# A change to a kernel

A Trainium2 kernel in raw Bass. Each change is traced through the code before it is run; then its result is given, and at the end why.

## The inputs

From the reference program:

~~~python
D_MODEL = 1024
BATCH = 1
SEQ = 512
DEPTH = 2
DEC_BATCH = 8
DEC_SEQ = 1
PAST_LEN = 512
PAGE_SIZE = 128
N_EVEN = (DEPTH + 1) // 2
N_ODD = DEPTH // 2
RMS_EPS = 1e-6
NEG = -1e30
HEAD_DIM = 64
A_HEADS = 8
A_WIDTH = A_HEADS * HEAD_DIM
A_BRANCHES = ((128, 1), (512, 4), (2048, 16))
A_MAX_WINDOW = 2048
A_KEYS = 128
A_BLOCK = 128
POOL_WINDOWS = (2, 4, 8, 16)
POOL_GROUPS = 4
POOL_WIDTH = D_MODEL - A_WIDTH
POOL_GROUP_DIM = POOL_WIDTH // POOL_GROUPS
POOL_HIST = max(POOL_WINDOWS) - 1
EVEN_IN = 3 * A_WIDTH + POOL_WIDTH
EVEN_MIX = A_WIDTH + POOL_WIDTH
GDN_HEADS = 8
GDN_DK = 128
GDN_DV = 128
GDN_QK = GDN_HEADS * GDN_DK
GDN_VW = GDN_HEADS * GDN_DV
GDN_CONV_CH = 2 * GDN_QK + GDN_VW
CONV_WIDTH = 4
GDN_CHUNK = 64
ODD_IN = GDN_CONV_CH + GDN_VW + 2 * GDN_HEADS
FFN_HIDDEN = -(-8 * D_MODEL // (3 * 256)) * 256
kernel_name = 'hybrid_dilated_pool_gdn_decoder_step'
F32 = jnp.float32
~~~

The reference program's inputs, by name, type and shape:

~~~text
x_prompt: float32 [1, 512, 1024]
x_sample: float32 [8, 1, 1024]
state_a_k: float32 [1, 8, 512, 8, 64]
state_a_v: float32 [1, 8, 512, 8, 64]
state_pool: float32 [1, 8, 15, 512]
state_conv: float32 [1, 8, 3, 3072]
state_gdn: float32 [1, 8, 8, 128, 128]
norm_mix: float32 [2, 1024]
norm_ffn: float32 [2, 1024]
w_in_a: float32 [1, 1024, 2048]
w_out_a: float32 [1, 1024, 1024]
w_pool: float32 [1, 4, 128, 128]
pool_scale: float32 [1, 512]
w_in_c: float32 [1, 1024, 4112]
w_conv_c: float32 [1, 4, 3072]
a_log_c: float32 [1, 8]
dt_bias_c: float32 [1, 8]
norm_out_c: float32 [1, 128]
w_out_c: float32 [1, 1024, 1024]
w_ffn_gate: float32 [2, 1024, 2816]
w_ffn_up: float32 [2, 1024, 2816]
w_ffn_down: float32 [2, 2816, 1024]
norm_final: float32 [1024]
~~~

## The kernel

This version passes the check below. Parts that the changes do not touch are left out, as marked.

~~~python
import math
from contextlib import ExitStack
import concourse.bass as bass
import numpy as np
from concourse import mybir
F32 = mybir.dt.float32
F32R = mybir.dt.float32r
ALU = mybir.AluOpType
ACT = mybir.ActivationFunctionType
AX = mybir.AxisListType
P = 128
D_MODEL = 1024
SEQ = 512
NS = 8
T = SEQ + NS
TH = T // 2
KD = D_MODEL // P
HEADS = 8
HD = 64
A_W = HEADS * HD
PAST = 512
POOL_HIST = 15
POOL_WINDOWS = (2, 4, 8, 16)
QB = SEQ // P
# ... lines 25 to 28 left out
CONV = 4
# ... lines 30 to 35 left out
KEYS_B = 96
KEYS = KEYS_A + KEYS_B + 1
# ... lines 38 to 40 left out
N_FFN = 2 * FT + KD * len(PARTS)
# ... lines 42 to 45 left out
N_ALL = N_FFN1 + N_FFN
BLOCK = KD * P
IN_A_TILES = [12, 13, 14, 15, 0, 4, 1, 5, 2, 6, 3, 7, 8, 9, 10, 11]
N_V = 12
C_ID = 0
C_ONE = C_ID + P
C_COL = C_ONE + P
# ... lines 53 to 110 left out
class Steps:
    def __init__(self, sem, names):
        self.sem, self.names, self.n = sem, {x: n for n, x in enumerate(names)}, 0
        assert len(self.names) == len(names)
    def at(self, name, turn=0):
        return turn * len(self.names) + self.names[name] + 1
    def all(self, turn=1):
        return turn * len(self.names)
    def done(self, name, instruction):
        assert self.names[name] == self.n % len(self.names), (name, self.n)
        self.n += 1
        instruction.then_inc(self.sem, 1)
def build(nc, a, o):
    ctx = ExitStack()
    with ctx:
        def sem(name):
            return ctx.enter_context(nc.semaphore(name))
        def sb(name, cols, dt=F32, stack=ctx):
            shape = [P, *cols] if isinstance(cols, (list, tuple)) else [P, cols]
            return stack.enter_context(nc.sbuf_tensor(name, shape, dt))
        NL = len(LEVELS)
        xT = sb("xT", [KD, T])
# ... lines 133 to 135 left out
        rstd = sb("rstd", T)
        ssum = sb("ssum", T)
        sq = sb("sq", [2, T])
        w_raw = sb("w_raw", [2, BLOCK])
        w_hi = sb("w_hi", [2, BLOCK], F32R)
        w_lo = sb("w_lo", [2, BLOCK], F32R)
# ... lines 142 to 147 left out
        g_hi = sb("g_hi", [KD, T], F32R)
        g_lo = sb("g_lo", [KD, T], F32R)
# ... lines 150 to 155 left out
        with ExitStack() as s:
# ... lines 157 to 172 left out
            with ExitStack() as s1:
                bias = sb("bias", SEQ, F32, s1)
# ... lines 175 to 191 left out
        with ExitStack() as s:
# ... lines 193 to 203 left out
            with ExitStack() as s1:
# ... lines 205 to 211 left out
                ab = sb("ab", T, F32, s1)
# ... lines 213 to 248 left out
                    s_in = sb("s_in", [NS, P], F32, s2)
                    dvexp = sb("dvexp", [2, SEQ], F32R, s2)
                    kv_rows = sb("kv_rows", [2, P], F32R, s2)
        osq, ors = sq[:, 0], sq[:, 1]
        with ExitStack() as s:
            y_fin = sb("y_fin", [KD, T], F32, s)
            y_tok = sb("y_tok", [QB + 1, D_MODEL], F32, s)
            r_tok = sb("r_tok", 2 * (QB + 1), F32, s)
        acc = ctx.enter_context(nc.psum_tensor("acc", [P, 4, 512], F32))
        aux = ctx.enter_context(nc.psum_tensor("aux", [P, 4, 512], F32))
        def turned_bank(b):
            return acc[:, 2] if b % 2 else aux[:, 2]
        def halves(x):
            return x.rearrange("p (b t) -> p b t", b=2)
        def apart(engine):
            engine.nop()
# ... lines 265 to 275 left out
        def accv(slot):
            return acc[:, 2 * slot:2 * slot + 2, 0:TH]
        def auxv(pair):
            return aux[:, 2 * pair:2 * pair + 2, 0:TH]
# ... lines 280 to 285 left out
        def column(tensor, n):
            return tensor[:, n:n + 1] if isinstance(n, int) else tensor[:, bass.ds(n, 1)]
        w_even, t_odd = (tw[:, r * 2 * P:(r + 1) * 2 * P].rearrange("p (g m) -> p g m", m=P) for r in range(2))
        ident = const[:, C_ID:C_ID + P]
        ones = const[:, C_ONE:C_ONE + P]
        eps_col = const[:, C_COL:C_COL + 1]
# ... lines 292 to 302 left out
        w_hi_made, w_lo_made = sem("w_hi_made"), sem("w_lo_made")
        acc_full = sem("acc_full")
        acc_read = sem("acc_read")
        h_hi_made, h_lo_made, sq_made, ss_added = (sem(n) for n in ("h_hi_made", "h_lo_made", "sq_made", "ss_added"))
        ss_clear, ss_full, ln_made, rstd_made = (sem(n) for n in ("ss_clear", "ss_full", "ln_made", "rstd_made"))
# ... lines 308 to 315 left out
        y_stored = sem("y_stored")
        y_fin_made = sem("y_fin_made")
# ... lines 318 to 393 left out
        at = {e: Steps(sem(f"mix_{e}"), n) for e, n in
              {"pe": pe_att, "dve": dve_att, "act": act_att, "pool": pool_att}.items()}
        pre = {e: Steps(sem(f"pre_{e}"), n) for e, n in {
            "pe": ["chist0", "chist1", "ab", "rows_turned"],
            "act": ["wab_hi", "exp_a", "exp_sp", "ln_sp", "beta"],
            "dve": ["chist0", "chist1", "wab_lo", "prod0", "prod1", "sum1", "prod2", "sum2", "half_r", "ab", "signed", "abs", "sp", "g", "cum",
                    "rows_hi", "beta_lo", "cum_lo", "tokcols", "ncol"],
            "pool": ["wab_zero", "acol_zero", "sign_b", "sign_a", "wab_pad_b0", "wab_pad_a0", "wab_pad_b1", "wab_pad_a1", "rows_zero", "zc", "kv_zero"],
        }.items()}
# ... lines 403 to 407 left out
        }.items()}
# ... lines 409 to 418 left out
        }.items()}
        gb = {e: Steps(sem(f"heads_b_{e}"), n) for e, n in {
            "pe": ["v0", "o0", "s0"] + [f"{x}{c}" for c in range(1, QB) for x in ("ks", "v", "o", "s")] + ["dx", "dqk", "dk_turned", "dv_turned", "outer"],
            "act": [f"v{c}" for c in range(QB)] + ["oT"],
            "dve": ["s0", "r1", "s1", "r2", "s2", "r3", "s3", "dv", "dqk", "do", "d_rows", "dk_lo", "dv_lo", "dvexp", "s_new"],
            "pool": ["s_decayed"],
        }.items()}
# ... lines 426 to 433 stand in the diff
            w = w[k0 * P:(k0 + kt) * P, 0:cols or w.shape[1]]
            return w.rearrange("(k p) (c m) -> c p k m", p=P, m=P)
        block = ctx.enter_context(nc.Block())
        @block.sync
        def _(sp):
            def load(n, slot, src, kt=KD):
                if not isinstance(n, int) or n >= 2:
                    sp.wait_ge(w_lo_made, n - 1)
                sp.dma_start(w_raw[:, slot, 0:kt * P].rearrange("p (k m) -> p k m", m=P), src).then_inc(w_loaded[slot], 16)
# ... lines 443 to 450 left out
            def cached(dst, src, t, signal):
                keys = src[0, :, :, 2 * t:2 * t + 2].rearrange("b t h d -> t b (h d)")
# ... lines 453 to 536 left out
            def tail_turn(it, first, second, third):
# ... lines 538 to 550 left out
                for n, src in third:
                    load(n, n % 2, src)
# ... lines 553 to 560 left out
            with sp.Fori(1, GH // 2 - 1) as i:
# ... lines 562 to 564 left out
            turn(GH - 1, 1, ahead=[src for n, src in gates[:2]])
# ... lines 566 to 569 left out
            for n, src in outs:
                load(n, n % 2, src)
            sp.wait_ge(b_dve.sem, b_dve.at(f"s{QB - 1}", GH - 1))
            sp.dma_start(o["gdn_prompt"][0, 0][GH - 1], state[:]).then_inc(st_stored, 16)
            load(N_OUT_C + 2, 0, out_c[2])
            load(N_OUT_C + 3, 1, out_c[3])
            sp.wait_ge(b_dve.sem, b_dve.at("s_new", GH - 1))
            sp.dma_start(o["gdn_sample"][0].rearrange("b h k v -> h k b v")[GH - 1], s_in[:]).then_inc(s_stored, 16)
            with sp.Fori(2, KD // 2) as i:
# ... lines 579 to 592 stand in the diff
            sp.wait_ge(copied, 16 * (2 * NS + 2))
            sp.wait_ge(s_stored, 16 * GH)
            sp.wait_ge(st_stored, 16 * GH)
            sp.wait_ge(zr_stored, 32 * GH)
        @block.tensor
        def _(pe):
            def product(n, slot, kt, xh, xl, hi_at=None, lo_at=None):
                if not isinstance(n, int) or n >= 2:
                    pe.wait_ge(acc_read, n - 1)
                pe.wait_ge(w_hi_made, n + 1)
                for part, (w, x, ready) in enumerate(((w_hi, xh, hi_at), (w_hi, xl, lo_at), (w_lo, xh, None))):
                    if part == 2:
                        pe.wait_ge(w_lo_made, n + 1)
                    for k in range(kt):
                        if ready:
                            pe.wait_ge(*ready(k))
                        for b in range(2):
                            last = nc.tensor.matmul(acc[:, 2 * slot + b, 0:TH], w[:, slot, k * P:(k + 1) * P],
# ... lines 611 to 616 stand in the diff
                    mm = nc.tensor.matmul(aux[:, b, 0:TH], ones, ssum[:, b * TH:(b + 1) * TH], start=True, stop=True)
                mm.then_inc(ss_full, 1)
            def normed(k):
                return {"hi_at": lambda kt: (h_hi_made, KD * k + kt + 1), "lo_at": lambda kt: (h_lo_made, KD * k + kt + 1)}
            def ffn(k, base, g_base):
                product(base, 0, KD, h_hi, h_lo, **normed(k))
                norm_sum(k)
                product(base + 1, 1, KD, h_hi, h_lo)
                for part, kt in enumerate(PARTS):
                    with pe.Fori(0 if part else 1, kt) as i:
# ... lines 627 to 635 stand in the diff
            pe.wait_ge(const_in, 16)
            pe.wait_ge(par_in, 32)
            nc.tensor.transpose(aux[:, 3, 0:45], par_rows[0:45, 0], ident[0:45, 0:45])
            U.done("par", nc.tensor.transpose(aux[:, 3, 64:64 + 96], par_rows[0:96, 1], ident[0:96, 0:96]))
            pe.wait_ge(xs_in, 16)
            for m in range(KD):
                tr = nc.tensor.transpose(aux[:, 2, m * NS:(m + 1) * NS], xs_tok[0:NS, m * P:(m + 1) * P], ident[0:NS, 0:NS])
            U.done("xs", tr)
            for m in range(KD):
                if m >= 2:
                    pe.wait_ge(up["dve"].sem, up["dve"].at(f"x{m - 2}"))
                for b in range(QB):
                    if m == 0:
                        pe.wait_ge(x_in[b], 16)
                    tr = nc.tensor.transpose(aux[:, m % 2, b * P:(b + 1) * P], x_tok[:, b, m * P:(m + 1) * P], ident)
                U.done(f"x{m}", tr)
            pe.wait_ge(up["dve"].sem, up["dve"].at(f"x{KD - 1}"))
            A, dve_at, act_at = at["pe"], at["dve"], at["act"]
            def turn_v(t):
                pe.wait_ge(acc_read, N_V + t + 1)
                if t:
                    pe.wait_ge(dve_at.sem, dve_at.at("dec_sel0" if t == 1 else f"dec_lo{t - 1}"))
                for b in range(QB):
                    tr = nc.tensor.transpose(acc[:, 3, b * P:(b + 1) * P], zT[:, 8 + t, b * P:(b + 1) * P], ident)
                A.done(f"v_turned{t}", tr)
            def own_rows(name, bank, tile):
                A.done(name, nc.tensor.transpose(bank[0:NS, 0:P], zT[:, tile, SEQ:T], ident))
            def turn_k(t):
                pe.wait_ge(acc_read, 6 + 2 * t)
# ... lines 665 to 673 left out
                for b in range(QB):
                    tr = nc.tensor.transpose(aux[:, 2, b * P:(b + 1) * P], zT[:, 4 + t, b * P:(b + 1) * P], ident)
                A.done(f"k_turned{t}", tr)
            def spread_q(t):
                pe.wait_ge(acc_read, 5 + 2 * t)
                pe.wait_ge(dve_at.sem, dve_at.at(f"pool_lo{t}"))
                for b in range(NS):
                    tr = nc.tensor.transpose(aux[:, b // 4, (b % 4) * P:(b % 4 + 1) * P], zT[:, t, SEQ + b:SEQ + b + 1].to_broadcast([P, P]), ident)
                A.done(f"q_spread{t}", tr)
            def pool_product(g):
                pe.wait_ge(at["pool"].sem, at["pool"].at(f"pool{g}"))
                pe.wait_ge(dve_at.sem, dve_at.at(f"tail_p{g}"))
                if g == 0:
                    pe.wait_ge(pool_in, 32)
                    pe.wait_ge(rstd_made, 1)
                else:
                    pe.wait_ge(dve_at.sem, dve_at.at(f"prod_b{g - 1}"))
                for b in range(2):
                    mm = nc.tensor.matmul(auxv(0)[:, b], wpool[:, g], pooled[:, g % 2, b * TH:(b + 1) * TH], start=True, stop=True)
                A.done(f"pooled{g}", mm)
            for n in range(N_V):
# ... lines 695 to 697 left out
                if n == 2:
                    pe.wait_ge(up["dve"].sem, up["dve"].all())
                    pe.wait_ge(hist_in, 16)
                    for g in range(4):
                        tr = nc.tensor.transpose(aux[:, 3, g * 120:(g + 1) * 120], hist_rows[0:120, g * P:(g + 1) * P], ident[0:120, 0:120])
                    A.done("hist_turned", tr)
                if n == 4:
                    pe.wait_ge(acc_read, 4)
                    for t in range(4):
                        tr = nc.tensor.transpose(aux[0:POOL_HIST + NS, 2, t * P:(t + 1) * P], zT[:, 12 + t, SEQ - POOL_HIST:T], ident)
# ... lines 708 to 714 left out
            def value_sixth(j):
                n = N_IN_A + N_V + j // 6
                if j % 6 == 0:
                    pe.wait_ge(acc_read, n if j else n - 1)
                    pe.wait_ge(w_hi_made, n + 1)
                if j % 6 == 4:
                    pe.wait_ge(w_lo_made, n + 1)
                w, x = ((w_hi, h_hi), (w_hi, h_lo), (w_lo, h_hi))[j % 6 // 2]
                for k in range(4 * (j % 2), 4 * (j % 2) + 4):
                    for b in range(2):
                        last = nc.tensor.matmul(acc[:, b, 0:TH], w[:, n % 2, k * P:(k + 1) * P], x[:, k, b * TH:(b + 1) * TH],
                                                start=j % 6 == 0 and k == 0, stop=j % 6 == 5 and k == KD - 1)
                if j % 6 == 5:
                    last.then_inc(acc_full, 1)
# ... lines 729 to 734 left out
            def out_part(part, heads, m=0):
                w, x = ((w_hi, g_hi), (w_hi, g_lo), (w_lo, g_hi))[part]
                for k in heads:
                    for b in range(2):
                        last = nc.tensor.matmul(acc[:, 2 * m + b, 0:TH], w[:, m, k * P:(k + 1) * P], x[:, k, b * TH:(b + 1) * TH],
# ... lines 740 to 742 left out
            def out_pieces_at(h, b):
                for _ in range(out_early.get((h, b), 0)):
                    j = pieces[0]
                    if j == 0:
                        pe.wait_ge(acc_read, N_OUT_A)
                        pe.wait_ge(w_hi_made, N_OUT_A + 1)
                        pe.wait_ge(dve_at.sem, dve_at.at("pool_lo3"))
                    if j == 2:
                        pe.wait_ge(w_lo_made, N_OUT_A + 1)
# ... lines 752 to 766 left out
            def turn_probs(h, b):
# ... lines 768 to 773 left out
                else:
                    pe.wait_ge(acc_read, N_V)
                if h and h % 2 == 0 and b == 1:
                    pe.wait_ge(dve_at.sem, dve_at.at(f"g_lo{h // 2 - 1}"))
                off = P * b * (b + 1) // 2
                for k in range(b + 1):
                    tr = nc.tensor.transpose(turned_bank(b)[:, k * P:(k + 1) * P], prob[:, h % 2, off + k * P:off + (k + 1) * P], ident)
                A.done(f"p_turned{h}{b}", tr)
            def weigh(h, b):
# ... lines 783 to 788 left out
                for k in range(b + 1):
                    mm = nc.tensor.matmul(aux[:, 3, b * HD:(b + 1) * HD], probT[:, b % 2, k * P:(k + 1) * P],
                                          v_tok[:, k, h * HD:(h + 1) * HD], start=k == 0, stop=k == b)
                A.done(f"pv{h}{b}", mm)
            def samples(h, b):
# ... lines 794 to 801 left out
                if (h, b) == (1, 2):
# ... lines 803 to 806 left out
                    for x in range(4):
                        mm = nc.tensor.matmul(acc[0:64, 3, KEYS - 1:KEYS + 1], dec_self[:, x], ones[:, 0:2], start=x == 0, stop=x == 3)
# ... lines 809 to 813 left out
                if (h, b) in out_at:
# ... lines 815 to 821 left out
                    for c in range(NS):
                        two = slice(c * 64, (c + 1) * 64)
                        nc.tensor.matmul(acc[0:64, 3, 0:P], dec_px[:, 0, two], cv[x % 2][:, c, 0], start=c == 0, stop=False)
                        mm = nc.tensor.matmul(acc[0:64, 3, 0:P], dec_px[0:KEYS_B + 1, 1, two], cv[x % 2][0:KEYS_B + 1, c, 1], start=False, stop=c == NS - 1)
# ... lines 826 to 832 left out
            def turn_out(t, bank):
                pe.wait_ge(dve_at.sem, dve_at.at(f"o{2 * t + 1}"))
                pe.wait_ge(dve_at.sem, dve_at.at(f"pT{2 * t + 1}3"))
                for b in range(QB):
                    tr = nc.tensor.transpose(bank[:, b * P:(b + 1) * P], o_tok[:, b], ident)
# ... lines 838 to 857 left out
            pe.wait_ge(w_hi_made, N_OUT_A + 2)
# ... lines 859 to 867 left out
            last.then_inc(acc_full, 1)
            pe.wait_ge(w_lo_made, N_OUT_A + 2)
# ... lines 870 to 872 left out
            last.then_inc(acc_full, 1)
# ... lines 874 to 878 left out
            def product_sixth(n, slot, j):
                if j == 0:
                    pe.wait_ge(acc_read, n - 1)
                    pe.wait_ge(w_hi_made, n + 1)
                if j == 4:
                    pe.wait_ge(w_lo_made, n + 1)
# ... lines 885 to 891 left out
                if j == 5:
                    last.then_inc(acc_full, 1)
# ... lines 894 to 904 left out
            for w, x, part in ((wab_hi, h_hi, 0), (wab_hi, h_lo, 1), (wab_lo, h_hi, 2)):
# ... lines 906 to 911 left out
                if part == 1:
                    pe.wait_ge(acc_read, N_IN_C + 1)
# ... lines 914 to 918 left out
            for j in range(6):
# ... lines 920 to 926 left out
                if j == 3:
                    pe.wait_ge(acc_read, N_IN_C + 2)
                    G.done("tail_k", nc.tensor.transpose(acc[0:11, 2, TH:TH + P], zc[:, 1, SEQ:CONV - 1 + T], ident))
            pe.wait_ge(pre["dve"].sem, pre["dve"].at("tokcols"))
            def out_third(m, part, heads):
                if part == 0 and heads[0] == 0:
                    pe.wait_ge(acc_read, N_OUT_C + m - 1)
                    pe.wait_ge(w_hi_made, N_OUT_C + m + 1)
# ... lines 935 to 938 left out
                if part == 2 and heads[0] == 0:
                    pe.wait_ge(w_lo_made, N_OUT_C + m + 1)
# ... lines 941 to 968 left out
            def turn(it, par, g_on, a_on, b_on, c_on):
# ... lines 970 to 985 left out
                def tail_rows(stage, h, name, n, zslot, slot):
                    pe.wait_ge(acc_read, n + 1)
# ... lines 988 to 1035 left out
                def samples(b0):
                    if b_on:
# ... lines 1038 to 1040 left out
                        for b in range(b0, b0 + NS // 2):
                            mm = nc.tensor.matmul(aux[:, 2, 2 * b:2 * b + 2], s_in[:, b], kq[:, b], start=True, stop=True)
# ... lines 1043 to 1144 left out
                if b_on:
# ... lines 1146 to 1148 left out
                    for b in range(2):
                        mm = nc.tensor.matmul(aux[:, 2 + b], kv_rows[0:72, 0], dvexp[0:72, b], start=True, stop=True)
# ... lines 1151 to 1163 left out
            def gb_outer():
                pe.wait_ge(gb["dve"].sem, gb["dve"].at("dvexp", GH - 1))
                for b in range(2):
                    mm = nc.tensor.matmul(aux[:, b], kv_rows[0:72, 0], dvexp[0:72, b], start=True, stop=True)
                B.done("outer", mm)
            def last_turn():
# ... lines 1170 to 1185 left out
                def samples(b0, b1):
# ... lines 1187 to 1189 left out
                    for b in range(b0, b1):
                        mm = nc.tensor.matmul(aux[:, 0, 2 * b:2 * b + 2], s_in[:, b], kq[:, b], start=True, stop=True)
# ... lines 1192 to 1225 left out
                tail_sum(hb, aux[:, 2:4, P:P + TH])
                wait(gb["dve"], "do")
                B.done("dv_turned", nc.tensor.transpose(aux[0:72, 0, 2 * P:3 * P], kv_cols[:, 1, 0:72], ident))
                outs_on(4)
            last_turn()
            for m in range(2):
# ... lines 1232 to 1234 left out
                for part in (0, 2, 1):
                    last = out_third(m, part, [GH - 1])
                last.then_inc(acc_full, 1)
            with pe.Fori(1, KD // 2) as i:
                for s in range(2):
# ... lines 1240 to 1263 stand in the diff
                act.wait_ge(w_loaded[slot], 16 * turn + 16)
                if not isinstance(n, int) or n >= 2:
                    act.wait_ge(acc_full, n - 1)
                nc.scalar.activation(w_hi[:, slot], w_raw[:, slot], ACT.Copy).then_inc(w_hi_made, 1)
# ... lines 1268 to 1280 stand in the diff
                nc.scalar.preload_act_table_set("natural_log_exp_and_others")
                act.wait_ge(ss_full, k + 1)
                nc.scalar.activation(halves(rstd), auxv(0), ACT.Ln, bias=eps_col, scale=1.0 / D_MODEL).then_inc(ln_made, 1)
                act.wait_ge(ln_made, k + 1)
                nc.scalar.activation(rstd[:], rstd[:], ACT.Exp, scale=-0.5).then_inc(rstd_made, 1)
            def ffn(k, base, g_base):
                convert(base + 1, 1, base // 2)
                norm_factor(k)
                nc.scalar.preload_act_table_set("silu_and_others")
                for part, kt in enumerate(PARTS):
                    def gate_up(i, converted=False):
                        n = base + 2 * i
                        if not converted:
                            convert(n + 1, 1, base // 2 + i)
                        act.wait_ge(acc_read, n + 1)
                        nc.scalar.activation(gate_s[:], gate_n[:], ACT.Silu).then_inc(silu_made, 1)
                        convert(n + 2, 0, base // 2 + i + 1)
                        act.wait_ge(gu_made, g_base + i + 1)
                        apart(act)
                        nc.scalar.activation(g_hi[:, i], gu[:], ACT.Copy).then_inc(g_hi_made, 1)
                    if part == 0:
                        gate_up(0, True)
                    with act.Fori(0 if part else 1, kt) as i:
                        gate_up(i)
                    base += 2 * kt
                    g_base += kt
                    def down(i, last):
# ... lines 1308 to 1395 left out
            act.wait_ge(acc_read, N_IN_C + 1)
# ... lines 1397 to 1403 left out
            act.wait_ge(pre_dve.sem, pre_dve.at("sp"))
# ... lines 1405 to 1407 left out
            act.wait_ge(acc_read, N_IN_C + 2)
# ... lines 1409 to 1415 left out
            def gate_silu_on(h):
                act.wait_ge(acc_read, N_GATE + h + 1)
                apart(act)
                nc.scalar.activation(gate_rows(h), gate_rows(h), ACT.Silu).then_inc(gate_silu, 1)
            def gate_hi_on(h):
                act.wait_ge(gate_og, h + 1)
                apart(act)
                nc.scalar.activation(g_hi[:, h], gate_rows(h), ACT.Copy).then_inc(gate_hi, 1)
# ... lines 1424 to 1432 left out
            def turn(it, par, base, g_on, a_on, b_on, c_on):
# ... lines 1434 to 1455 left out
                def last_tap(stage, name, r, h, zslot, n):
                    act.wait_ge(acc_read, n + 1)
                    apart(act)
                    stage.done(f"tap_{name}", nc.scalar.activation(y[:, r], zc[:, zslot, CONV - 1:], ACT.Copy,
                                                                   scale=column(wconv[:, CONV - 1], r * GH + h)))
# ... lines 1461 to 1470 left out
                if a_on:
# ... lines 1472 to 1488 left out
                    for c in (0, 2):
                        A.done(f"du{c}", nc.scalar.activation(decay_u[:, c // 2], decay_u[:, c // 2], ACT.Exp, scale=-1.0,
                                                              bias=tokcols[:, c, bass.ds(64 + ha, 1)]))
# ... lines 1492 to 1601 left out
            nc.scalar.preload_act_table_set("natural_log_exp_and_others")
            act.wait_ge(gb["pe"].sem, gb["pe"].at(f"o{QB - 1}", GH - 1))
            B.done("oT", nc.scalar.activation(yo[:, 1, 0:SEQ], aux[:, 3], ACT.Copy))
            tail_sq(GH - 1, 1)
            convert(N_OUT_C + 1, 1, N_OUT_C // 2)
            tail_factor(GH - 1, aux[:, 2:4, P:P + TH])
            gate_hi_on(7)
            def out(i):
                for s in range(2):
                    n = N_OUT_C + 2 * i + s
                    if s or not isinstance(i, int):
                        convert(n + 1, 1 - s, N_OUT_C // 2 + i + s)
                    norm_tile(3, 2 * i + s, s, acc_read, n + 1)
            out(0)
            with act.Fori(1, KD // 2) as i:
# ... lines 1617 to 1636 stand in the diff
                dve.wait_ge(w_hi_made, n + 1)
                nc.vector.tensor_tensor(w_lo[:, slot], w_raw[:, slot], w_hi[:, slot].bitcast(F32), ALU.subtract).then_inc(w_lo_made, 1)
            def norm_tile(k, m, x_sem=None, x_at=None):
                if k == 4:
                    return
                dve.wait_ge(h_hi_made, KD * k + m + 1)
# ... lines 1643 to 1650 stand in the diff
            def ffn(k, base, g_base):
                convert(base + 1, 1)
                dve.wait_ge(rstd_made, k + 1)
                for part, kt in enumerate(PARTS):
                    def gate_up(i, converted=False):
                        n, g = base + 2 * i, g_base + i
# ... lines 1657 to 1662 left out
                        dve.wait_ge(acc_read, n + 2)
                        nc.vector.tensor_tensor(gu[:], up_n[:], gate_s[:], ALU.mult).then_inc(gu_made, 1)
                        dve.wait_ge(g_hi_made, g + 1)
                        nc.vector.tensor_tensor(g_lo[:, i], gu[:], g_hi[:, i].bitcast(F32), ALU.subtract).then_inc(g_lo_made, 1)
                    if part == 0:
                        gate_up(0, True)
                    with dve.Fori(0 if part else 1, kt) as i:
                        gate_up(i)
                    base += 2 * kt
                    g_base += kt
                    with dve.Fori(0, KD // 2 - 1) as i:
                        for s in range(2):
                            convert(base + 2 * i + s + 1, 1 - s)
                            add_to_stream(base + 2 * i + s, 2 * i + s, s)
                            if part == 2:
# ... lines 1678 to 1700 left out
            dve.wait_ge(rstd_made, 1)
# ... lines 1702 to 1712 left out
            def score_samples(t):
# ... lines 1714 to 1717 left out
                for x in range(2):
                    if t:
                        dve.wait_ge(A.sem, A.at(f"sum_{'ab'[x]}{t - 1}"))
                    A.done(f"prod_{'ab'[x]}{t}", nc.vector.tensor_tensor(prod[0:ext[x], x].rearrange("p (b m) -> p b m", m=P), spread[0:ext[x]],
                                                                        ck[t % 2][0:ext[x], :, x], ALU.mult))
                for x in range(2):
                    dve.wait_ge(A.sem, A.at(f"prod_{'ab'[x]}{t}"))
                    A.done(f"sum_{'ab'[x]}{t}", nc.vector.tensor_reduce(
                        dec_s[0:ext[x], x].rearrange("p (b h) -> p b h", h=HEADS)[:, :, 2 * t:2 * t + 2],
                        prod[0:ext[x], x].rearrange("p (b r d) -> p b r d", b=NS, d=HD), AX.X, ALU.add))
# ... lines 1728 to 1811 left out
            def head_lo(t, bank):
                dve.wait_ge(act_at.sem, act_at.at(f"g_hi{t}"))
                A.done(f"g_lo{t}", nc.vector.tensor_tensor(g_lo[:, t, 0:SEQ], bank, g_hi[:, t, 0:SEQ].bitcast(F32), ALU.subtract))
            dve.wait_ge(tab_in, 16)
            for h in range(HEADS + 1):
                if h < HEADS:
# ... lines 1818 to 1820 left out
                    dve.wait_ge(A.sem, A.at(f"bias{h}"))
# ... lines 1822 to 1889 left out
            dve.wait_ge(rstd_made, 3)
# ... lines 1891 to 1897 left out
            R.done("ab", nc.vector.tensor_tensor(halves(ab), aux[:, 2:4, 0:TH], halves(rstd), ALU.mult))
# ... lines 1899 to 1907 left out
            R.done("sp", nc.vector.scalar_tensor_tensor(abt[0:104, 2], abt[0:104, 0], 0.0, abt[0:104, 1], ALU.max, ALU.add))
# ... lines 1909 to 1930 left out
            def gate_raw_on(h):
                dve.wait_ge(acc_full, N_GATE + h + 1)
                nc.vector.tensor_tensor(halves(gate_rows(h)), accv(h % 2), halves(rstd), ALU.mult).then_inc(acc_read, 1)
# ... lines 1934 to 1937 left out
            def gate_lo_on(h):
                dve.wait_ge(gate_hi, h + 1)
                nc.vector.tensor_tensor(g_lo[:, h], gate_rows(h), g_hi[:, h].bitcast(F32), ALU.subtract).then_inc(gate_lo, 1)
# ... lines 1941 to 2206 left out
            B.done("dvexp", nc.vector.tensor_tensor(dvexp[0:72].rearrange("p a (c m) -> p (a c) m", m=P), kv_rows[0:72, 1].bitcast(F32).unsqueeze(1).to_broadcast([72, NS, P]),
                                                    delta[0:72, G_SEL:G_SEL + GH].unsqueeze(2).to_broadcast([72, NS, P]), ALU.mult))
            def new_samples():
                own(gb["pe"], "outer", GH - 1)
                own(gb["pool"], "s_decayed", GH - 1)
                B.done("s_new", nc.vector.tensor_tensor(s_in[:].rearrange("p b m -> p (b m)"), s_in[:].rearrange("p b m -> p (b m)"),
                                                        aux[:, 0:2].rearrange("p a t -> p (a t)"), ALU.add))
            def out(i):
                for s in range(2):
                    if s or not isinstance(i, int):
                        convert(N_OUT_C + 2 * i + s + 1, 1 - s)
                    add_to_stream(N_OUT_C + 2 * i + s, 2 * i + s, s)
                    norm_tile(3, 2 * i + s)
            out(0)
            new_samples()
            with dve.Fori(1, KD // 2) as i:
# ... lines 2223 to 2234 stand in the diff
                if k:
# ... lines 2236 to 2251 stand in the diff
            pool.wait_ge(up["pe"].sem, up["pe"].all())
            pool.dma_start(cnt[:], a["pool_table"].rearrange("p (g t) -> p g t", g=4)).then_inc(pool_in, 16)
            pool.dma_start(wpool[:], a["w_pool"][0].rearrange("g c d -> c g d")).then_inc(pool_in, 16)
            pool.dma_start(hist_rows[0:120], a["state_pool"][0].rearrange("b j c -> (b j) c")).then_inc(hist_in, 16)
            pool.dma_start(dec_tab[0:64], a["decode_table"]).then_inc(dec_in, 16)
# ... lines 2257 to 2261 left out
            for g in range(4):
                pool.wait_ge(acc_read, g + 1)
                src = zT[:, 12 + g]
                for n in range(g + 1):
                    dst, s = run[:, n % 2], 1 << n
                    A.done(f"run{g}{n}a", nc.gpsimd.tensor_tensor(dst[:, s:SEQ], src[:, s:SEQ], src[:, 0:SEQ - s], ALU.add))
                    A.done(f"run{g}{n}b", nc.gpsimd.tensor_copy(dst[:, 0:s], src[:, 0:s]))
                    pool.wait_ge(A.sem, A.at(f"run{g}{n}b"))
                    src = dst
                mean = run[:, (g + 1) % 2]
                A.done(f"mean{g}", nc.gpsimd.tensor_tensor(mean[:, 0:SEQ], src[:, 0:SEQ], cnt[:, g, 0:SEQ], ALU.mult))
# ... lines 2273 to 2291 left out
            pool.wait_ge(acc_full, N_OUT_A + 1)
# ... lines 2293 to 2314 left out
            pool.wait_ge(acc_read, N_IN_C)
# ... lines 2316 to 2384 left out
~~~

## The check

Each version is built for the chip and then run in the instruction-level simulator with its race detector on. The run must end, and the outputs must be finite and agree with the reference within bounds. A version can fail by a data race, a semaphore race, a deadlock, NaN or inf, wrong values, a read of memory that it has not written, or a refusal by the build. The simulator fills memory that was never written with NaN and refuses most reads of bytes that still belong to an earlier tile.

## Change 1, to the kernel above

~~~diff
--- before.py
+++ after.py
@@ -426,8 +426,9 @@
         gt = {e: Steps(sem(f"heads_t_{e}"), n) for e, n in {"pe": ["osum"], "act": ["o_sq", "o_ln", "o_rs"], "dve": ["on"]}.items()}
         gate_silu, gate_og, gate_hi, gate_lo = (sem(f"gate_{n}") for n in ("silu", "og", "hi", "lo"))
         fin = {e: Steps(sem(f"fin_{e}"), n) for e, n in {
-            "pe": ["y0", "y1", "y2", "sums", "y3", "y4"], "act": ["ln", "ln_s", "rstd", "rstd_s", "y_tok1", "y_tok3"],
-            "dve": ["y_tok0", "y_tok2", "y_tok4"]}.items()}
+            "pe": ["half", "sums", "ys", "y0", "y1", "y2", "y3_high", "y3_low"],
+            "act": ["ln", "rstd", "ys", "y1", "y2_low", "y3_high"],
+            "dve": ["add_a", "sq_a", "ss_a", "sq_b", "ss_b", "y0", "y2_high", "y3_low"]}.items()}
         w_in_a, w_out_a = a["w_in_a"][0], a["w_out_a"][0]
         w_in_c, w_out_c = a["w_in_c"][0], a["w_out_c"][0]
         def column_blocks(w, k0=0, kt=KD, cols=None):
@@ -579,14 +580,19 @@
                 for s in range(2):
                     load(N_OUT_C + 2 * i + s, s, out_c[2 * i + s])
             ffn(1, N_FFN1)
-            for b in range(QB + 1):
-                copier = fin["act" if b in (1, 3) else "dve"]
-                sp.wait_ge(copier.sem, copier.at(f"y_tok{b}"))
-                if b < QB:
-                    sp.dma_start(o["y_prompt"][0, b * P:(b + 1) * P, :], y_tok[:, b]).then_inc(y_stored, 16)
-                else:
-                    sp.dma_start(o["y_sample"].rearrange("b t d -> (b t) d"), y_tok[0:NS, b]).then_inc(y_stored, 16)
-            sp.wait_ge(y_stored, 16 * (QB + 1))
+            def store(engine, name, b, cols):
+                sp.wait_ge(fin[engine].sem, fin[engine].at(name))
+                sp.dma_start(o["y_prompt"][0, b * P:(b + 1) * P, cols], y_tok[:, b, cols]).then_inc(y_stored, 16)
+            whole, low, high = slice(0, D_MODEL), slice(0, D_MODEL // 2), slice(D_MODEL // 2, D_MODEL)
+            sp.wait_ge(fin["act"].sem, fin["act"].at("ys"))
+            sp.dma_start(o["y_sample"].rearrange("b t (m p) -> (b t m) p", p=P), y_tok[0:KD * NS, QB, 0:P]).then_inc(y_stored, 16)
+            store("dve", "y0", 0, whole)
+            store("act", "y1", 1, whole)
+            store("act", "y2_low", 2, low)
+            store("dve", "y2_high", 2, high)
+            store("act", "y3_high", 3, high)
+            store("dve", "y3_low", 3, low)
+            sp.wait_ge(y_stored, 16 * (QB + 3))
             sp.wait_ge(stored, 16 * 5)
             for q in range(2):
                 sp.wait_ge(k_stored[q], 32)
@@ -611,6 +617,19 @@
                                                     x[:, k, b * TH:(b + 1) * TH], start=part == 0 and k == 0,
                                                     stop=part == 2 and k == kt - 1)
                 last.then_inc(acc_full, 1)
+            def product_by_halves(n, slot, kt, xh, xl):
+                pe.wait_ge(acc_read, n - 1)
+                pe.wait_ge(w_hi_made, n + 1)
+                pe.wait_ge(w_lo_made, n + 1)
+                for b in range(2):
+                    for part, (w, x) in enumerate(((w_hi, xh), (w_hi, xl), (w_lo, xh))):
+                        for k in range(kt):
+                            last = nc.tensor.matmul(acc[:, 2 * slot + b, 0:TH], w[:, slot, k * P:(k + 1) * P],
+                                                    x[:, k, b * TH:(b + 1) * TH], start=part == 0 and k == 0,
+                                                    stop=part == 2 and k == kt - 1)
+                    if b == 0:
+                        fin["pe"].done("half", last)
+                last.then_inc(acc_full, 1)
             def norm_sum(k):
                 pe.wait_ge(ss_added, KD * (k + 1))
                 for b in range(2):
@@ -627,9 +646,13 @@
                         product(base + 2 * i, 0, KD, h_hi, h_lo)
                         product(base + 2 * i + 1, 1, KD, h_hi, h_lo)
                     base += 2 * kt
-                    with pe.Fori(0, KD // 2) as i:
+                    final = base + KD == N_ALL
+                    with pe.Fori(0, KD // 2 - 1 if final else KD // 2) as i:
                         product(base + 2 * i, 0, kt, g_hi, g_lo, lambda j: (g_hi_made, g_base + j + 1), lambda j: (g_lo_made, g_base + j + 1))
                         product(base + 2 * i + 1, 1, kt, g_hi, g_lo)
+                    if final:
+                        product(N_ALL - 2, 0, kt, g_hi, g_lo)
+                        product_by_halves(N_ALL - 1, 1, kt, g_hi, g_lo)
                     base += KD
                     g_base += kt
             U = up["pe"]
@@ -1240,24 +1263,34 @@
                     product(N_OUT_C + 2 * i + s, s, KD, g_hi, g_lo)
             ffn(3, N_FFN1, FT)
             Z, fd, fa = fin["pe"], fin["dve"], fin["act"]
-            banks = [acc[:, 0:2], acc[:, 2:4], aux[:, 0:2], acc[:, 0:2], acc[:, 2:4]]
+            banks = [aux[:, 0:2], aux[:, 2:4], acc[:, 0:2], acc[:, 2:4]]
+            def turn_y(b, tiles):
+                for m in tiles:
+                    tr = nc.tensor.transpose(banks[b][:, m // 4, (m % 4) * P:(m % 4 + 1) * P], y_fin[:, m, b * P:(b + 1) * P], ident)
+                return tr
+            def token_sums(chunks):
+                for c in chunks:
+                    mm = nc.tensor.matmul(acc[:, 2, 2 * c:2 * c + 2], ssum[:, c * P:(c + 1) * P], ones[:, 0:2], start=True, stop=True)
+                return mm
+            pe.wait_ge(fd.sem, fd.at("ss_a"))
+            token_sums(range(2))
+            pe.wait_ge(rstd_made, 4)
+            pe.wait_ge(y_fin_made, KD - 1)
+            turn_y(0, range(KD - 1))
+            turn_y(1, range(4))
+            pe.wait_ge(fd.sem, fd.at("ss_b"))
+            token_sums(range(2, QB))
+            Z.done("sums", nc.tensor.matmul(acc[0:KD * NS, 2, 2 * QB:2 * QB + 2], ssum[:, SEQ:T].unsqueeze(2).to_broadcast([P, NS, KD]),
+                                            ones[:, 0:2], start=True, stop=True))
             pe.wait_ge(y_fin_made, KD)
+            Z.done("ys", nc.tensor.transpose(acc[0:KD * NS, 2, P:2 * P], y_fin[:, :, SEQ:T].rearrange("p m t -> p t m"), ident))
+            Z.done("y0", turn_y(0, [KD - 1]))
+            Z.done("y1", turn_y(1, range(4, KD)))
             pe.wait_ge(acc_read, N_ALL)
-            pe.wait_ge(rstd_made, 4)
-            for b in range(QB + 1):
-                rows_b = P if b < QB else NS
-                if b == 3:
-                    pe.wait_ge(ss_added, KD * 5)
-                    for c in range(QB + 1):
-                        rows_c = P if c < QB else NS
-                        mm = nc.tensor.matmul(aux[0:rows_c, 2, 2 * c:2 * c + 2], ssum[:, c * P:c * P + rows_c], ones[:, 0:2], start=True, stop=True)
-                    Z.done("sums", mm)
-                    pe.wait_ge(fd.sem, fd.at("y_tok0"))
-                if b == 4:
-                    pe.wait_ge(fa.sem, fa.at("y_tok1"))
-                for m in range(KD):
-                    tr = nc.tensor.transpose(banks[b][0:rows_b, m // 4, (m % 4) * P:(m % 4 + 1) * P], y_fin[:, m, b * P:b * P + rows_b], ident)
-                Z.done(f"y{b}", tr)
+            Z.done("y2", turn_y(2, range(KD)))
+            Z.done("y3_high", turn_y(3, range(4, KD)))
+            pe.wait_ge(fa.sem, fa.at("ys"))
+            Z.done("y3_low", turn_y(3, range(4)))
         @block.scalar
         def _(act):
             def convert(n, slot, turn):
@@ -1268,13 +1301,17 @@
             def gamma(k, m):
                 return column(par, KD * NORM_ROWS[k] + m)
             def norm_tile(k, m, slot, x_sem, x_at):
-                if k or not isinstance(m, int) or m >= 2:
+                final = k == 4 and isinstance(m, int) and m == KD - 1
+                if final:
+                    nc.scalar.preload_act_table_set("natural_log_exp_and_others")
+                elif k or not isinstance(m, int) or m >= 2:
                     act.wait_ge(ss_added, KD * k + m - 1)
                 act.wait_ge(x_sem, x_at)
                 apart(act)
                 if k < 4:
                     nc.scalar.activation(h_hi[:, m], xT[:, m], ACT.Copy, scale=gamma(k, m)).then_inc(h_hi_made, 1)
-                nc.scalar.activation(sq[:, slot], xT[:, m], ACT.Square).then_inc(sq_made, 1)
+                if not final:
+                    nc.scalar.activation(sq[:, slot], xT[:, m], ACT.Square).then_inc(sq_made, 1)
                 if k == 4:
                     nc.scalar.activation(y_fin[:, m], xT[:, m], ACT.Copy, scale=gamma(k, m)).then_inc(y_fin_made, 1)
             def norm_factor(k):
@@ -1617,20 +1654,20 @@
                 out(i)
             ffn(3, N_FFN1, FT)
             Z, zp = fin["act"], fin["pe"]
-            nc.scalar.preload_act_table_set("natural_log_exp_and_others")
+            def keep_y(name, done, rows_b, b, src, cols):
+                act.wait_ge(zp.sem, zp.at(done))
+                Z.done(name, nc.scalar.activation(y_tok[0:rows_b, b, cols], src, ACT.Copy, scale=r_tok[0:rows_b, 2 * b:2 * b + 1]))
             act.wait_ge(zp.sem, zp.at("sums"))
-            for name, fn, src_t, kw in (("ln", ACT.Ln, aux[:, 2], dict(bias=eps_col, scale=1.0 / D_MODEL)), ("rstd", ACT.Exp, r_tok, dict(scale=-0.5))):
-                if name == "rstd":
-                    act.wait_ge(Z.sem, Z.at("ln_s"))
-                Z.done(name, nc.scalar.activation(r_tok[:, 0:2 * QB], src_t[:, 0:2 * QB], fn, **kw))
-                if name == "ln":
-                    kw = dict(bias=eps_col[0:NS], scale=1.0 / D_MODEL)
-                Z.done(name + "_s", nc.scalar.activation(r_tok[0:NS, 2 * QB:2 * QB + 2], src_t[0:NS, 2 * QB:2 * QB + 2], fn, **kw))
-            act.wait_ge(Z.sem, Z.at("rstd_s"))
-            for b in (1, 3):
-                act.wait_ge(zp.sem, zp.at(f"y{b}"))
-                Z.done(f"y_tok{b}", nc.scalar.activation(y_tok[:, b], (acc[:, 2:4] if b == 1 else acc[:, 0:2]).rearrange("p a t -> p (a t)"),
-                                                         ACT.Copy, scale=r_tok[:, 2 * b:2 * b + 1]))
+            nc.scalar.activation(r_tok[:, 0:2 * QB], acc[:, 2, 0:2 * QB], ACT.Ln, bias=eps_col, scale=1.0 / D_MODEL)
+            Z.done("ln", nc.scalar.activation(r_tok[0:KD * NS, 2 * QB:2 * QB + 2], acc[0:KD * NS, 2, 2 * QB:2 * QB + 2], ACT.Ln,
+                                              bias=eps_col[0:KD * NS], scale=1.0 / D_MODEL))
+            act.wait_ge(Z.sem, Z.at("ln"))
+            Z.done("rstd", nc.scalar.activation(r_tok[:], r_tok[:], ACT.Exp, scale=-0.5))
+            act.wait_ge(Z.sem, Z.at("rstd"))
+            keep_y("ys", "ys", KD * NS, QB, acc[0:KD * NS, 2, P:2 * P], slice(0, P))
+            keep_y("y1", "y1", P, 1, aux[:, 2:4].rearrange("p a t -> p (a t)"), slice(0, D_MODEL))
+            keep_y("y2_low", "y2", P, 2, acc[:, 0], slice(0, D_MODEL // 2))
+            keep_y("y3_high", "y3_high", P, 3, acc[:, 3], slice(D_MODEL // 2, D_MODEL))
         @block.vector
         def _(dve):
             def convert(n, slot):
@@ -1643,8 +1680,26 @@
                 nc.vector.scalar_tensor_tensor(h_lo[:, m], xT[:, m], column(par, KD * NORM_ROWS[k] + m), h_hi[:, m].bitcast(F32),
                                                ALU.mult, ALU.subtract).then_inc(h_lo_made, 1)
             def add_to_stream(n, m, slot):
+                if isinstance(n, int) and n == N_ALL - 1:
+                    add_last(m, slot)
+                    return
                 dve.wait_ge(acc_full, n + 1)
                 nc.vector.tensor_tensor(halves(xT[:, m]), accv(slot), halves(xT[:, m]), ALU.add).then_inc(acc_read, 1)
+            def add_last(m, slot):
+                Z, half = fin["dve"], (slice(0, TH), slice(TH, T))
+                def squares(x, waits):
+                    for at in waits:
+                        dve.wait_ge(*at)
+                    Z.done(f"sq_{'ab'[x]}", nc.vector.tensor_tensor(sq[:, 1, half[x]], xT[:, m, half[x]], xT[:, m, half[x]], ALU.mult))
+                    dve.wait_ge(Z.sem, Z.at(f"sq_{'ab'[x]}"))
+                    dve.wait_ge(ss_added, KD * 5 - 1)
+                    Z.done(f"ss_{'ab'[x]}", nc.vector.tensor_tensor(ssum[:, half[x]], ssum[:, half[x]], sq[:, 1, half[x]], ALU.add))
+                dve.wait_ge(fin["pe"].sem, fin["pe"].at("half"))
+                Z.done("add_a", nc.vector.tensor_tensor(xT[:, m, half[0]], acc[:, 2 * slot, 0:TH], xT[:, m, half[0]], ALU.add))
+                squares(0, [(Z.sem, Z.at("add_a")), (ss_added, KD * 5 - 2)])
+                dve.wait_ge(acc_full, N_ALL)
+                nc.vector.tensor_tensor(xT[:, m, half[1]], acc[:, 2 * slot + 1, 0:TH], xT[:, m, half[1]], ALU.add).then_inc(acc_read, 1)
+                squares(1, [(acc_read, N_ALL)])
             def scaled(out, n, slot):
                 dve.wait_ge(acc_full, n + 1)
                 nc.vector.tensor_tensor(halves(out), accv(slot), halves(rstd), ALU.mult).then_inc(acc_read, 1)
@@ -2223,12 +2278,12 @@
                 out(i)
             ffn(3, N_FFN1, FT)
             Z, zp, za = fin["dve"], fin["pe"], fin["act"]
-            dve.wait_ge(za.sem, za.at("rstd_s"))
-            for b, bank in ((0, acc[:, 0:2]), (2, aux[:, 0:2]), (4, acc[:, 2:4])):
-                rows_b = P if b < QB else NS
-                dve.wait_ge(zp.sem, zp.at(f"y{b}"))
-                Z.done(f"y_tok{b}", nc.vector.tensor_scalar(y_tok[0:rows_b, b], bank[0:rows_b].rearrange("p a t -> p (a t)"),
-                                                            r_tok[0:rows_b, 2 * b:2 * b + 1], None, ALU.mult))
+            dve.wait_ge(za.sem, za.at("rstd"))
+            for name, done, b, src, cols in (("y0", "y0", 0, aux[:, 0:2].rearrange("p a t -> p (a t)"), slice(0, D_MODEL)),
+                                             ("y2_high", "y2", 2, acc[:, 1], slice(D_MODEL // 2, D_MODEL)),
+                                             ("y3_low", "y3_low", 3, acc[:, 2], slice(0, D_MODEL // 2))):
+                dve.wait_ge(zp.sem, zp.at(done))
+                Z.done(name, nc.vector.tensor_scalar(y_tok[:, b, cols], src, r_tok[:, 2 * b:2 * b + 1], None, ALU.mult))
         @block.gpsimd
         def _(pool):
             def add_squares(k):
@@ -2236,16 +2291,17 @@
                     pool.wait_ge(ss_full, k)
                 nc.gpsimd.memset(ssum[:], 0.0).then_inc(ss_clear, 1)
                 pool.wait_ge(ss_clear, k + 1)
-                def add(i):
-                    for s in range(2):
+                def add(i, slots=2):
+                    for s in range(slots):
                         before = KD * k + 2 * i + s
                         pool.wait_ge(sq_made, before + 1)
                         if k or s or not isinstance(i, int):
                             pool.wait_ge(ss_added, before)
                         nc.gpsimd.tensor_tensor(ssum[:], ssum[:], sq[:, s], ALU.add).then_inc(ss_added, 1)
                 add(0)
-                with pool.Fori(1, KD // 2) as i:
+                with pool.Fori(1, KD // 2 - 1) as i:
                     add(i)
+                add(KD // 2 - 1, 1 if k == 4 else 2)
             add_squares(0)
             A, up_dve, pe_at, dve_at, act_at = at["pool"], up["dve"], at["pe"], at["dve"], at["act"]
             pool.wait_ge(up_dve.sem, up_dve.all())
~~~

### Trace

1. The diff, hunk by hunk.
 - `fin` names: PE gets 8 steps, ACT 6, DVE 8.
 - SP: seven stores from `y_tok`, wait `16 * (QB + 3)`.
 - PE `product_by_halves`: acc banks 2 and 3, step `half`.
 - PE `ffn`: the last down product is split off as N_ALL-2 and N_ALL-1.
 - PE tail: `token_sums` into acc bank 2, `ys` into acc bank 2 columns 128:256, y0 in aux 0:2, y1 in aux 2:4, y2 in acc 0:2, y3 in acc 2:4.
 - ACT `norm_tile`: the last tile drops its Square and its `ss_added` wait.
 - ACT tail: Ln, Exp over `r_tok[:]`, four copies.
 - DVE `add_last`: halves of xT, `sq[:, 1]`, `ssum`.
 - DVE tail: three scalings.
 - Pool `add_squares`: Fori 1..2, then `add(3, 1 or 2)`, for every k.

2. Step counts. PE issues half, sums, ys, y0, y1, y2, y3_high, y3_low, as listed. ACT issues ln, rstd, ys, y1, y2_low, y3_high. DVE issues add_a, sq_a, ss_a, sq_b, ss_b, y0, y2_high, y3_low. All match. The stores number 1 + 2 + 2 + 2 = 7 = QB + 3.

3. The split product. In part 2, `final = base + KD == N_ALL`, and the Fori runs i = 0, 1, 2, which is six products. N_ALL-2 uses slot 0 and N_ALL-1 uses slot 1. The g_hi and g_lo waits were met in the first product. `acc_full` is raised once per product. `half` ends bank 2 and the b = 1 pass writes bank 3, so `add_a`, reading `acc[:, 2]`, has the bank to itself. This closes.

4. `add_last`. Tile 5 was the last user of `sq[:, 1]`. Its Pool add brings `ss_added` to 32 + 6 = 38, which is `KD * 5 - 2`. The ssum add waits for 39, Pool's last increment with `slots=1`. ACT gives `sq_made` 39 times in all, and Pool's last wait is 38 + 1 = 39. Chunks 0 and 1 read ssum columns 0:256, inside half 0 (0:260). The second half waits `acc_read` N_ALL before squaring. The call with an integer n comes from left-out lines; `dve.Fori(0, KD // 2 - 1)` leaves the last pair outside the loop, which fits.

5. Sample rows. The stationary operand broadcast as [P, NS, KD] gives row t*8+m. `y_fin` rearranged as "p m t -> p t m" gives the same order, and "(b t m) p" matches it in DRAM. The 64 rows agree with `KD * NS`.

6. Pool `add_squares`, run by hand. The guard is `if k or s or not isinstance(i, int): pool.wait_ge(ss_added, before)`. It omitted the wait only for k = 0, i = 0, s = 0, where before = 0 and nothing is needed.
 - Now for k = 0: `add(0)` gives before = 0 with no wait, and before = 1 with wait 1.
 - The Fori gives i = 1, 2: before = 2, 3, 4, 5, all with waits, since i is a register value.
 - Then `add(KD // 2 - 1, 2)` has i = 3, a Python int. With s = 0 and k = 0 the guard is false, so before = 6 waits only `sq_made` 7. With s = 1 it waits `ss_added` 7.
 In the earlier loop `Fori(1, KD // 2)` reached i = 3 as a non-int, so the wait for 6 was there.

7. Does another wait order add 6 after add 5? Add 5 writes `ssum[:]` and raises `ss_added` to 6. Add 6 reads and writes `ssum[:]`. Its only wait is `sq_made` 7, raised by ACT's Square of tile m = 6. Before that Square, `norm_tile` waits `ss_added, KD * k + m - 1` = 5. That proves add 4 is complete, not add 5. The other operand that chain touches, `sq[:, 0]`, is covered; ssum is not. Nothing printed orders the completion of add 5 before add 6's read.

8. Can Pool queue order stand in? The Trainium skill's GPSIMD Engine Reference says completion does not hold back the next Pool instruction; the stale read it measured is across cores. Here both adds use the same partitions per core, so silicon may well give the right sum. In the simulator's race detector this is nevertheless a read after write with no semaphore. Apart from that first add, which needs nothing, the code guards every other ssum add with `ss_added`, and the memset with `pool.wait_ge(ss_clear, k + 1)`. For k = 1 to 4, `k` is true and the wait stands.

9. Acc bank 2 at the tail. After `Z.done("sums", ...)`, ACT reads `acc[:, 2, 0:2 * QB]` with Ln. PE waits only `y_fin_made` KD and transposes `ys` into `acc[0:KD * NS, 2, P:2 * P]`. ACT's eighth y_fin copy precedes its Ln, so that wait does not cover the Ln. Different columns of one bank still collide: the Trainium skill's PSUM page says a TensorE write and a ScalarE read on one bank and quadrant raise `PSUM_COLLISION`. Quadrants 0 and 1 are shared. This is a second unordered pair. By contrast `y3_low` waits `fa.at("ys")`, which covers its own overwrite.

10. `r_tok`. The second Ln writes columns 8:10 only on partitions 0:64. The Exp reads `r_tok[:]`, all 10 columns on 128 partitions, so `r_tok[64:128, 8:10]` is read with no printed writer. The old code kept those rows out. This is a third fault, of the unwritten-read kind, but it comes at the very end of the kernel.

11. Other banks. y0 in aux 0:2 follows `rstd_made` 4, so norm 3's Ln is over. y2 waits `acc_read` N_ALL, and y3_high writes bank 3 after that same wait. ACT reads acc bank 0 while DVE reads bank 1. These close.

12. Weighing. The missing `ss_added` 6 wait is met first, in the first norm of layer 0, and holds on every schedule because no edge exists. The bank 2 conflict comes next, also a race, and the partial `r_tok` read last. The forecast is a data race on `ssum` in Pool's `add(3)` for k = 0. The remaining doubt is whether the detector treats back-to-back Pool instructions as ordered; even then the bank 2 pair comes before the `r_tok` read.

Verdict before the run: it fails with a data race (chance of passing: 4 in 100).

### Result

The version was refused by the build.

~~~text
AssertionError: matmul: the stationary operand (lhsT) lowers to [[520, 128], [1, 8], [0, 8]], which must be a [K, M] pattern with exactly one free dimension (got 3 dims including the partition dim); slice or rearrange lhsT so its free dims merge (the compiler back end: "RHS AP can only have one free dimension")
  line 2438, in kernel: build(nc, a, o)
  line 603, in build: @block.tensor
  line 1283, in _: Z.done("sums", nc.tensor.matmul(acc[0:KD * NS, 2, 2 * QB:2 * QB + 2], ssum[:, SEQ:T].unsqueeze(2).to_broadcast([P, NS, KD]),
~~~

## Trying a fix

The build refuses the `sums` matmul at line 1283: its stationary operand, `ssum[:, SEQ:T].unsqueeze(2).to_broadcast([P, NS, KD])`, lowers to `[1, 8]` and `[0, 8]` behind the partition dimension, and those steps do not merge. Step 5 checked only the row order and the count of 64 rows. The same slip follows in the `ys` transpose, whose data operand has steps 1 and 520. Both need 64 columns in t, m order whose free dims merge into one. `sq[:, 0]` is free once `ss_added` is 39, for which DVE has waited, so DVE can pack both there. The refusal also hides steps 6, 9 and 10: Pool's integer i = 3 skips the wait for 6, PE writes `ys` into the bank that the Ln reads, and the Exp reads `r_tok` rows 64:128, columns 8:10, unwritten by printed lines. Each is mended at its own line.

~~~diff
--- before.py
+++ after.py
@@ -429,5 +429,5 @@
             "pe": ["half", "sums", "ys", "y0", "y1", "y2", "y3_high", "y3_low"],
             "act": ["ln", "rstd", "ys", "y1", "y2_low", "y3_high"],
-            "dve": ["add_a", "sq_a", "ss_a", "sq_b", "ss_b", "y0", "y2_high", "y3_low"]}.items()}
+            "dve": ["add_a", "sq_a", "ss_a", "sq_b", "ss_b", "sum_cols", "y_cols", "y0", "y2_high", "y3_low"]}.items()}
         w_in_a, w_out_a = a["w_in_a"][0], a["w_out_a"][0]
         w_in_c, w_out_c = a["w_in_c"][0], a["w_out_c"][0]
@@ -1281,8 +1281,11 @@
             pe.wait_ge(fd.sem, fd.at("ss_b"))
             token_sums(range(2, QB))
-            Z.done("sums", nc.tensor.matmul(acc[0:KD * NS, 2, 2 * QB:2 * QB + 2], ssum[:, SEQ:T].unsqueeze(2).to_broadcast([P, NS, KD]),
+            pe.wait_ge(fd.sem, fd.at("sum_cols"))
+            Z.done("sums", nc.tensor.matmul(acc[0:KD * NS, 2, 2 * QB:2 * QB + 2], sq[:, 0, 0:KD * NS],
                                             ones[:, 0:2], start=True, stop=True))
             pe.wait_ge(y_fin_made, KD)
-            Z.done("ys", nc.tensor.transpose(acc[0:KD * NS, 2, P:2 * P], y_fin[:, :, SEQ:T].rearrange("p m t -> p t m"), ident))
+            pe.wait_ge(fd.sem, fd.at("y_cols"))
+            pe.wait_ge(fa.sem, fa.at("ln"))
+            Z.done("ys", nc.tensor.transpose(acc[0:KD * NS, 2, P:2 * P], sq[:, 0, KD * NS:2 * KD * NS], ident))
             Z.done("y0", turn_y(0, [KD - 1]))
             Z.done("y1", turn_y(1, range(4, KD)))
@@ -1663,5 +1666,6 @@
                                               bias=eps_col[0:KD * NS], scale=1.0 / D_MODEL))
             act.wait_ge(Z.sem, Z.at("ln"))
-            Z.done("rstd", nc.scalar.activation(r_tok[:], r_tok[:], ACT.Exp, scale=-0.5))
+            nc.scalar.activation(r_tok[:, 0:2 * QB], r_tok[:, 0:2 * QB], ACT.Exp, scale=-0.5)
+            Z.done("rstd", nc.scalar.activation(r_tok[0:KD * NS, 2 * QB:2 * QB + 2], r_tok[0:KD * NS, 2 * QB:2 * QB + 2], ACT.Exp, scale=-0.5))
             act.wait_ge(Z.sem, Z.at("rstd"))
             keep_y("ys", "ys", KD * NS, QB, acc[0:KD * NS, 2, P:2 * P], slice(0, P))
@@ -2279,4 +2283,10 @@
             ffn(3, N_FFN1, FT)
             Z, zp, za = fin["dve"], fin["pe"], fin["act"]
+            dve.wait_ge(Z.sem, Z.at("ss_b"))
+            Z.done("sum_cols", nc.vector.tensor_copy(sq[:, 0, 0:KD * NS].rearrange("p (t m) -> p t m", m=KD),
+                                                     ssum[:, SEQ:T].unsqueeze(2).to_broadcast([P, NS, KD])))
+            dve.wait_ge(y_fin_made, KD)
+            Z.done("y_cols", nc.vector.tensor_copy(sq[:, 0, KD * NS:2 * KD * NS].rearrange("p (t m) -> p t m", m=KD),
+                                                   y_fin[:, :, SEQ:T].rearrange("p m t -> p t m")))
             dve.wait_ge(za.sem, za.at("rstd"))
             for name, done, b, src, cols in (("y0", "y0", 0, aux[:, 0:2].rearrange("p a t -> p (a t)"), slice(0, D_MODEL)),
@@ -2296,5 +2306,5 @@
                         before = KD * k + 2 * i + s
                         pool.wait_ge(sq_made, before + 1)
-                        if k or s or not isinstance(i, int):
+                        if k or s or not isinstance(i, int) or i:
                             pool.wait_ge(ss_added, before)
                         nc.gpsimd.tensor_tensor(ssum[:], ssum[:], sq[:, s], ALU.add).then_inc(ss_added, 1)
~~~

Both stationary operands become 64 adjacent columns, and DVE's step list grows to ten in issue order. PE waits for each packing, while ACT's Ln needs only `sums`, so the new waits form no cycle. The Pool wait, the bank 2 order and the split Exp close the other three. What remains is the two rearranged copies being accepted by the build, and left-out lines of `ffn` that decide whether the last pair arrives with integer indices. Chance of passing: 80 in 100.

The patched version passed the check.

The run confirms that the patched version builds and passes; it was not run on a chip. Flat operands cure the refusal. No run tested alone the `ys` packing, `or i`, the `ln` wait or the split Exp. The `ln` wait gives up overlap: `y0` and `y1`, in other banks, queue behind it. Their last transposes, which need `y_fin_made` but not Ln, could be issued before it, with the names in `fin` put in that order.

## Why change 1 failed

The deciding rule comes from the message: the free dimensions of a stationary operand have to merge into one. Before the change the printed code kept to it. The sums took plain slices, `ssum[:, c * P:c * P + rows_c]`, and each final transpose took `y_fin[:, m, b * P:b * P + rows_b]`, one tile and one run of columns. The build, which comes before any run, stopped there, so the pairs that the trace suspected were never put to the detector.

On a chip. The build refuses this version, so no program exists and nothing reaches a chip.

The trace in hindsight. Step 5 stopped short. What it says of the order and the count holds, and it took up exactly the right operand, "broadcast as [P, NS, KD]", but it checked only the row order and the count of 64 rows, and passed over whether PE could take such a pattern as stationary. A step for operand legality was missing altogether.

Step 12 and the verdict are false in the kind of failure: they forecast a data race, although a refusal by the build precedes any run.

The suspicions of steps 6 to 10 rest on printed lines and were not tested. The patched version removes all three: `or i` restores the wait for `ss_added` 6 in layer 0, PE waits for `ln` before it writes `ys` into acc bank 2, and the Exp is split so that `r_tok[64:128, 8:10]` is not read. As they went in together with the flat operands, the pass does not show whether the check would have reported any of them, the Pool pair included.

To carry over. When a change makes the stationary operand of a matmul, or the data operand of a transpose, a broadcast or rearranged view, write out the step and count pairs and check that the free dims merge into one, before checking element order or synchronisation.
